# A change to a kernel

A Trainium2 kernel in raw Bass. Each change is traced through the code before it is run; then its result is given, and at the end why.

## The inputs

From the reference program:

~~~python
D_MODEL = 1024
BATCH = 1
SEQ = 1024
DEPTH = 1
MEM_LEN = 256
SB_HEADS = 8
SB_HEAD_DIM = D_MODEL // 16
SB_WIDTH = SB_HEADS * SB_HEAD_DIM
SB_BLOCK = 128
RET_HEADS = 4
RET_QK_DIM = D_MODEL // 8
RET_V_DIM = 2 * RET_QK_DIM
RET_QK_WIDTH = RET_HEADS * RET_QK_DIM
RET_V_WIDTH = RET_HEADS * RET_V_DIM
RET_CHUNK = 128
ROPE_BASE = 10000.0
N_BRANCHES = 2
OFF_SB_Q = 0
OFF_SB_K = OFF_SB_Q + SB_WIDTH
OFF_SB_V = OFF_SB_K + SB_WIDTH
OFF_RET_Q = OFF_SB_V + SB_WIDTH
OFF_RET_K = OFF_RET_Q + RET_QK_WIDTH
OFF_RET_V = OFF_RET_K + RET_QK_WIDTH
OFF_RET_G = OFF_RET_V + RET_V_WIDTH
OFF_GATE = OFF_RET_G + RET_V_WIDTH
IN_WIDTH = OFF_GATE + N_BRANCHES * D_MODEL
MEM_HEADS = 4
MEM_HEAD_DIM = D_MODEL // MEM_HEADS
FFN_HIDDEN = -(-8 * D_MODEL // (3 * 256)) * 256
DN_ALPHA = (2.0 * DEPTH) ** 0.25
DN_BETA = (8.0 * DEPTH) ** -0.25
LN_EPS = 1e-5
kernel_name = "hybrid_stickbreak_retention_deepnorm"
_drawn_inputs = setup_inputs
def setup_inputs(seed: int = 0) -> dict:
    key = jax.random.key(seed)
    ks = jax.random.split(key, 24)
    nrm = lambda k, shape: jax.random.normal(k, shape, jnp.float32)
    def dense(k, fan_in, fan_out, scale=1.0):
        return nrm(k, (DEPTH, fan_in, fan_out)) * (fan_in ** -0.5) * scale
    gain = lambda k: 1.0 + 0.02 * nrm(k, (DEPTH, D_MODEL))
    bias = lambda k, n: 0.02 * nrm(k, (DEPTH, n))
    col_scale = jnp.concatenate([
        jnp.ones((OFF_SB_V,), jnp.float32),
        jnp.full((SB_WIDTH,), DN_BETA, jnp.float32),
        jnp.ones((2 * RET_QK_WIDTH,), jnp.float32),
        jnp.full((RET_V_WIDTH,), DN_BETA, jnp.float32),
        jnp.ones((RET_V_WIDTH + N_BRANCHES * D_MODEL,), jnp.float32)])
    mem_kv_scale = jnp.concatenate([jnp.ones((D_MODEL,), jnp.float32),
                                    jnp.full((D_MODEL,), DN_BETA, jnp.float32)])
    return {
        "x": nrm(ks[0], (BATCH, SEQ, D_MODEL)),
        "mem": nrm(ks[1], (BATCH, MEM_LEN, D_MODEL)),
        "w_in": dense(ks[2], D_MODEL, IN_WIDTH) * col_scale,
        "b_gate": bias(ks[3], N_BRANCHES * D_MODEL),
        "w_sb_o": dense(ks[4], SB_WIDTH, D_MODEL),
        "w_ret_o": dense(ks[5], RET_V_WIDTH, D_MODEL),
        "w_mix_o": dense(ks[6], D_MODEL, D_MODEL, DN_BETA),
        "ln1_g": gain(ks[7]),
        "ln1_b": bias(ks[8], D_MODEL),
        "w_mem_q": dense(ks[9], D_MODEL, D_MODEL),
        "w_mem_kv": dense(ks[10], D_MODEL, 2 * D_MODEL) * mem_kv_scale,
        "w_mem_o": dense(ks[11], D_MODEL, D_MODEL, DN_BETA),
        "ln2_g": gain(ks[12]),
        "ln2_b": bias(ks[13], D_MODEL),
        "w_ffn_in": dense(ks[14], D_MODEL, 2 * FFN_HIDDEN, DN_BETA),
        "w_ffn_out": dense(ks[15], FFN_HIDDEN, D_MODEL, DN_BETA),
        "ln3_g": gain(ks[16]),
        "ln3_b": bias(ks[17], D_MODEL),
    }
def setup_inputs(seed=0):
    import zlib
    import numpy as np
    out = dict(_drawn_inputs(seed))
    spreads = {}
    factors = {'b_gate': 38.346,
     'ln1_g': 7.769,
     'ln1_b': 8.092,
     'ln2_g': 7.929,
     'ln2_b': 7.542,
     'ln3_g': 8.162,
     'ln3_b': 8.212}
    for name, (base, spread) in spreads.items():
        noise = np.random.default_rng([zlib.crc32(name.encode()), seed]).standard_normal(out[name].shape)
        drawn = base * np.exp(spread * noise) if base else spread * noise
        out[name] = __import__('jax').numpy.asarray(drawn.astype(out[name].dtype))
    for name, factor in factors.items():
        out[name] = (out[name] * factor).astype(out[name].dtype)
    return out
~~~

## The kernel

This version passes the check below. Parts that the changes do not touch are left out, as marked.

~~~python
from contextlib import ExitStack
import numpy as np
import concourse.bass as bass
from concourse import mybir
ALU = mybir.AluOpType
ACT = mybir.ActivationFunctionType
F32 = mybir.dt.float32
F32R = mybir.dt.float32r
AX_X = mybir.AxisListType.X
P = 128
D = 1024
SEQ = 1024
HALF = 512
# ... lines 14 to 59 left out
def f32(ap):
    return ap.bitcast(F32)
def half(hf):
    return slice(hf * HALF, (hf + 1) * HALF)
def layer_program(nc, xT, memT, stream8, params, rope, consts, ret_branch, mid_x, hidden_store, outT):
    ctx = ExitStack()
    with ctx:
        def sem(name):
            return ctx.enter_context(nc.semaphore(name))
        def sb(stack, name, shape, dt=F32):
            return stack.enter_context(nc.sbuf_tensor(name, shape, dt))
# ... lines 71 to 91 left out
            y_total, y_total_sq, y_mean2, y_rstd = (
                sb(st, n, [P, HALF]) for n in ("y_total", "y_total_sq", "y_mean2", "y_rstd"))
        acc = sb(ctx, "acc", [P, KT, SEQ])
        w_raw = sb(ctx, "w_raw", [P, 2, D])
        w_hi = [sb(ctx, f"w_hi{s}", [P, D], F32R) for s in range(2)]
        w_lo = [sb(ctx, f"w_lo{s}", [P, D], F32R) for s in range(2)]
        par = sb(ctx, "par", [P, 64])
        one = sb(ctx, "one", [P, 1])
        root_table = sb(ctx, "root_table", [P, 3])
        ident = sb(ctx, "ident", [P, P])
        causal = sb(ctx, "causal", [P, P])
        neg = sb(ctx, "neg", [P, P])
        ln_ones = sb(ctx, "ln_ones", [P, P], F32R)
        with ExitStack() as st:
            rq_hi, rq_lo = sb(st, "rq_hi", [P, SEQ], F32R), sb(st, "rq_lo", [P, SEQ], F32R)
            rk_hi, rk_lo = sb(st, "rk_hi", [P, SEQ], F32R), sb(st, "rk_lo", [P, SEQ], F32R)
            rv_hi, rv_lo = sb(st, "rv_hi", [P, QT, RET_V], F32R), sb(st, "rv_lo", [P, QT, RET_V], F32R)
            tmp_a, tmp_b = sb(st, "tmp_a", [P, SEQ]), sb(st, "tmp_b", [P, SEQ])
            with ExitStack() as s2:
                kt_hi, kt_lo = sb(s2, "kt_hi", [P, 4, P], F32R), sb(s2, "kt_lo", [P, 4, P], F32R)
                state_hi, state_lo = sb(s2, "state_hi", [P, RET_V], F32R), sb(s2, "state_lo", [P, RET_V], F32R)
            rope_sb = sb(st, "rope_sb", [P, 2, SEQ])
            rp_hi, rp_lo = sb(st, "rp_hi", [P, 2, HALF], F32R), sb(st, "rp_lo", [P, 2, HALF], F32R)
            ret_out = sb(st, "ret_out", [P, 2, HALF])
            rt_sum, rt_sq = sb(st, "rt_sum", [P, HALF]), sb(st, "rt_sq", [P, HALF])
            rt_sum_hi, rt_sum_lo, rt_sq_hi, rt_sq_lo = (
                sb(st, n, [P, HALF], F32R) for n in ("rt_sum_hi", "rt_sum_lo", "rt_sq_hi", "rt_sq_lo"))
            r_mean2, r_rstd = sb(st, "r_mean2", [P, HALF]), sb(st, "r_rstd", [P, HALF])
            silu_g = sb(st, "silu_g", [P, 2, SEQ])
            diag = sb(st, "diag", [P, P])
            ret_ones = sb(st, "ret_ones", [P, P], F32R)
        with ExitStack() as st:
            ret_hi, ret_lo = sb(st, "ret_hi", [P, KT, SEQ], F32R), sb(st, "ret_lo", [P, KT, SEQ], F32R)
            gate_ret = sb(st, "gate_ret", [P, 2, SEQ])
        with ExitStack() as st:
            sb_out = sb(st, "sb_out", [P, 4, SEQ])
            with ExitStack() as s2:
                stick_set(s2, 0)
                stick = sb(s2, "stick", [P, 2, SEQ + 1])
                wT_hi, wT_lo = sb(s2, "wT_hi", [P, 2, SEQ], F32R), sb(s2, "wT_lo", [P, 2, SEQ], F32R)
                vT = sb(s2, "vT", [P, SEQ])
            for pieces in (sq_hi, sq_lo, sk_hi, sk_lo, sv_hi, sv_lo, beta):
                pieces.reverse()
            gate_sb = sb(st, "gate_sb", [P, EARLY, SEQ])
            with ExitStack() as s2:
                sb(s2, "gap1", [P, SEQ])
                sbo_hi, sbo_lo = sb(s2, "sbo_hi", [P, 4, SEQ], F32R), sb(s2, "sbo_lo", [P, 4, SEQ], F32R)
                gate_late = sb(s2, "gate_late", [P, KT - EARLY, SEQ])
        with ExitStack() as st:
            a_hi, a_lo = [], []
            for hf in range(2):
# ... lines 143 to 149 stand in the diff
        with ExitStack() as st:
            t_hi, t_lo = {}, {}
            for j in (2, 3):
                t_hi[j], t_lo[j] = (sb(st, f"t{j}_{n}", [P, QUART, HALF], F32R) for n in ("hi", "lo"))
            with ExitStack() as s2:
                sums_c = sb(s2, "sums_c", [P, HALF])
            with ExitStack() as s2:
                sb(s2, "gap2", [P, HALF])
                early_hi, early_lo = sb(s2, "early_hi", [P, 4, HALF], F32R), sb(s2, "early_lo", [P, 4, HALF], F32R)
            h_raw = sb(st, "h_raw", [P, TURNS, HALF])
            with ExitStack() as s2:
                y_sq, y_t = sb(s2, "y_sq", [P, 4, HALF]), sb(s2, "y_t", [P, 2, HALF])
            h_hi, h_lo = sb(st, "h_hi", [P, TURNS, HALF], F32R), sb(st, "h_lo", [P, TURNS, HALF], F32R)
            w_next = sb(st, "w_next", [P, 2, D])
            sums_a = sb(st, "sums_a", [P, 3, HALF])
            with ExitStack() as s2:
                b12_hi, b12_lo = sb(s2, "b12_hi", [P, QUART, HALF], F32R), sb(s2, "b12_lo", [P, QUART, HALF], F32R)
            t_hi[4] = sb(st, "t4_hi", [P, QUART, HALF], F32R)
            t_lo[4] = sb(st, "t4_lo", [P, QUART, HALF], F32R)
            sums_b = sb(st, "sums_b", [P, 2, HALF])
        with ExitStack() as st:
            w_turns = sb(st, "w_turns", [P, 2, 2, D], F32R)
            far2_hi, far2_lo = sb(st, "far2_hi", [P, 4, HALF], F32R), sb(st, "far2_lo", [P, 4, HALF], F32R)
            sb(st, "gap3", [P, 13, HALF])
            far3_hi, far3_lo = sb(st, "far3_hi", [P, 2, HALF], F32R), sb(st, "far3_lo", [P, 2, HALF], F32R)
            w_sixth = sb(st, "w_sixth", [P, 2, D], F32R)
            y_total_hi, y_total_lo, y_total_sq_hi, y_total_sq_lo = (
                sb(st, n, [P, HALF], F32R) for n in ("y_total_hi", "y_total_lo", "y_total_sq_hi", "y_total_sq_lo"))
        with ExitStack() as st:
            ln_t = sb(st, "ln_t", [P, 4, HALF])
            mem_raw = sb(st, "mem_raw", [P, KT, MEM])
            mem_hi, mem_lo = sb(st, "mem_hi", [P, KT, MEM], F32R), sb(st, "mem_lo", [P, KT, MEM], F32R)
            mk_hi, mk_lo = sb(st, "mk_hi", [P, 2, MEM], F32R), sb(st, "mk_lo", [P, 2, MEM], F32R)
            mv_T = sb(st, "mv_T", [P, 2, MEM])
            mv_hi, mv_lo = sb(st, "mv_hi", [P, 2, MEM_DIM], F32R), sb(st, "mv_lo", [P, 2, MEM_DIM], F32R)
            with ExitStack() as s2:
                mq_hi, mq_lo = sb(s2, "mq_hi", [P, 2, SEQ], F32R), sb(s2, "mq_lo", [P, 2, SEQ], F32R)
                prob = [sb(s2, f"prob{hf}", [P, 4, MEM]) for hf in range(2)]
                pT_hi = [sb(s2, f"pT_hi{hf}", [P, 2, HALF], F32R) for hf in range(2)]
                pT_lo = [sb(s2, f"pT_lo{hf}", [P, 2, HALF], F32R) for hf in range(2)]
                neg_max, row_sum, inv_sum = ([sb(s2, f"{n}{hf}", [P, 4]) for hf in range(2)]
# ... lines 191 to 196 stand in the diff
        consts_loaded, consts_ready = sem("consts_loaded"), sem("consts_ready")
        x_loaded = [sem(f"x_loaded{k}") for k in range(KT)]
        x_hi_done, x_split = sem("x_hi_done"), sem("x_split")
        unit_ready = sem("unit_ready")
        unit_drained = [sem(f"unit_drained{s}") for s in range(2)]
        rope_loaded, rope_products, rotated, rot_hi, rot_split = (
            sem(n) for n in ("rope_loaded", "rope_products", "rotated", "rot_hi", "rot_split"))
        rv_hi_done = sem("rv_hi_done")
        rz_ready, rp_hi_done, diag_masked, diag_hi, diag_lo, rp_split = (
            sem(n) for n in ("rz_ready", "rp_hi_done", "diag_masked", "diag_hi", "diag_lo", "rp_split"))
        ret_copied, rt_added, rt_hi, rt_split, norm_ready = (
            sem(n) for n in ("ret_copied", "rt_added", "rt_hi", "rt_split", "norm_ready"))
        r_mean_sq, r_var, r_std, r_rstd_ready, ret_centered, ret_normed, ret_gated = (
            sem(n) for n in ("r_mean_sq", "r_var", "r_std", "r_rstd_ready", "ret_centered", "ret_normed", "ret_gated"))
        ret_hi_done, ret_split = sem("ret_hi_done"), sem("ret_split")
        stick_edge, fill_ready, fill_drained = sem("stick_edge"), sem("fill_ready"), sem("fill_drained")
        qk_hi, fill_hi, v_turned, sv_hi_done, sv_split, z_ready, z_masked, z_read, stick_scanned = (
            sem(n) for n in ("qk_hi", "fill_hi", "v_turned", "sv_hi_done", "sv_split", "z_ready", "z_masked", "z_read",
                             "stick_scanned"))
        acc_saved, acc_back = sem("acc_saved"), sem("acc_back")
        w_ready, wt_ready, wt_hi, wt_split, sbo_ready, sbo_stored = (
            sem(n) for n in ("w_ready", "wt_ready", "wt_hi", "wt_split", "sbo_ready", "sbo_stored"))
        sbo_hi_done, sbo_split, branch_summed = sem("sbo_hi_done"), sem("sbo_split"), sem("branch_summed")
        mem_loaded, mem_hi_done, mem_split = sem("mem_loaded"), sem("mem_hi_done"), sem("mem_split")
        mkq_hi, s_ready, max_ready, neg_ready, exp_done, inv_ready, prob_ready = (
            sem(n) for n in ("mkq_hi", "s_ready", "max_ready", "neg_ready", "exp_done", "inv_ready", "prob_ready"))
        turn_ready, turn_hi, turn_split = sem("turn_ready"), sem("turn_hi"), sem("turn_split")
        t_ready, t_hi_done, t_split_pool, t_split_dve, form_summed = (
            sem(n) for n in ("t_ready", "t_hi_done", "t_split_pool", "t_split_dve", "form_summed"))
        p1_held, u2_held, p5_held, u3_held, c11_done, c22_done, c21_done, c12_done = (
            sem(n) for n in ("p1_held", "u2_held", "p5_held", "u3_held", "c11_done", "c22_done", "c21_done", "c12_done"))
        mid_stored = [sem(f"mid_stored{j}") for j in range(2)]
        gate_ready, hidden_ready = sem("gate_ready"), sem("hidden_ready")
        hidden_stored = [sem(f"hidden_stored{j}") for j in range(2)]
        o_loaded, h_loaded = [sem(f"o_loaded{j}") for j in range(2)], x_loaded[1:1 + TURNS]
        pool_tiles = sem("pool_tiles")
        h_hi_done, h_split, tile_done = (sem(n) for n in ("h_hi_done", "h_split", "tile_done"))
        out_stored = (sem("out_stored"), *x_loaded[1 + TURNS:3 + TURNS])
        y_reloaded = (x_loaded[0], x_loaded[3 + TURNS])
        class Norm:
            def __init__(self, tag):
                (self.summed, self.squared, self.total_added, self.square_added, self.total_ready, self.total_hi,
                 self.total_split, self.sums_taken, self.mean_sq, self.var, self.std, self.inverted, self.centered,
                 self.scaled, self.a_hi, self.a_split, self.affine, self.hi, self.done) = (
                    sem(f"{tag}_{n}") for n in (
                        "summed", "squared", "total_added", "square_added", "total_ready", "total_hi",
                        "total_split", "sums_taken", "mean_sq", "var", "std", "inverted", "centered",
                        "scaled", "a_hi", "a_split", "affine", "hi", "done"))
        n1, n2 = Norm("n1"), Norm("n2")
        def raw(p):
            return w_next if p % 2 else w_raw
        def sum_slot(n):
            return sums_a[:, n % 5, :] if n % 5 < 3 else sums_b[:, n % 5 - 3, :]
        def turn_slot(n, j):
            if j == 3:
                return acc[:, QUART + TURN_ORDER[n], half(0)]
# ... lines 253 to 322 left out
        def _(sp):
# ... lines 324 to 367 left out
            for q in range(2 * KT):
# ... lines 369 to 373 left out
                sp.dma_start(mid_x[k][:, half(hf)], acc[:, k, half(hf)]).then_inc(mid_stored[hf], 16)
# ... lines 375 to 406 left out
        def _(pool):
# ... lines 408 to 435 left out
            def normed_part_lo(q):
# ... lines 437 to 439 left out
                pool.tensor_tensor(lo, acc[:, k, half(hf)], f32(hi), ALU.subtract).then_inc(n2.done, 1)
# ... lines 441 to 446 left out
            def out_lo(m):
                w = out_width(m)
                hi, lo = (part[:, 0:w] for part in out_weight(m))
# ... lines 450 to 515 left out
        def _(pe):
# ... lines 517 to 559 left out
            with pe.Fori(0, RET_HEADS) as h:
# ... lines 561 to 577 left out
                def turn_keys():
                    pe.wait_ge(ret_centered, h * 2)
                    for part, keys in enumerate((rk_hi, rk_lo)):
                        for b in range(4):
                            x = pe.transpose(aux[:, 2 + part, b * P:(b + 1) * P], f32(keys[:, b * P:(b + 1) * P]), ident[:])
# ... lines 583 to 723 left out
                    x.then_inc(sbo_ready, 1)
            def fill(use, ks):
                kind, c, hf = fill_use(use)
                s = c % 2
                for k in ks:
                    wk = slice(k * P, (k + 1) * P)
                    if k == 0:
                        pe.wait_ge(fill_drained, use)
                        if hf == 0:
                            pe.wait_ge(w_split, c + 1)
                    x = pe.matmul(aux[:, 3, :], w_hi[s][:, wk], x_lo[:, k, half(hf)], start=(k == 0), stop=False,
                                  skip_group_check=True)
                    if k == 0 and hf == 0:
                        x.then_inc(chunk_started, 1)
                    pe.matmul(aux[:, 3, :], w_hi[s][:, wk], x_hi[:, k, half(hf)], start=False, stop=False,
                              skip_group_check=True)
                    x = pe.matmul(aux[:, 3, :], w_lo[s][:, wk], x_hi[:, k, half(hf)], start=False, stop=(k == KT - 1),
                                  skip_group_check=True)
                    if k == KT - 1:
                        x.then_inc(fill_ready, 1)
            for g in range(STEPS + 1):
                p, qt = divmod(g, QT)
                if g:
                    turn_w(g - 1, 0)
                if g < STEPS:
                    logits(g)
                    fill(*fill_slot(g, 0))
                if g:
                    turn_w(g - 1, 1)
                    if p and qt == 1:
                        turn_next_v(p)
                        fill(*fill_slot(g, 1))
                        sb_values(g - 1, 0)
                    else:
                        sb_values(g - 1, 0)
                        if g < STEPS:
                            fill(*fill_slot(g, 1))
                    sb_values(g - 1, 1)
                else:
                    fill(*fill_slot(g, 1))
            pe.wait_ge(z_read, 2 * STEPS)
            for k in range(4):
                u = free_unit(U_GSB, 0, 0, k)
                project(CH_GSB + k, (CH_GSB + k) % 2, halves(u), x_hi, x_lo).then_inc(unit_ready, 1)
            for hf in range(2):
                u = free_unit(U_GSB, 0, 0, 4 + hf)
                project(CH_GSB + 4, CH_GSB % 2, [(u[:, half(hf)], half(hf))], x_hi, x_lo, begins=hf == 0
                        ).then_inc(unit_ready, 1)
            for n in range(KT):
                u = free_unit(U_GSB, 0, 0, 6 + n)
                c = CH_GSB + 5 + n // 2
                project(c, c % 2, halves(u), sbo_hi, sbo_lo, kts=4, w0=4 * (n % 2),
# ... lines 776 to 782 stand in the diff
                            pe.wait_ge(m.total_hi, 2 * hf + b + 1)
                        x = pe.matmul(aux[:, 2 * b + hf, :], ln_ones[:], t[:], start=part == 0, stop=part == 1,
                                      skip_group_check=True)
                x.then_inc(m.sums_taken, 1)
            def residual(m, chunk, first):
                def tiles(q, ks, **how):
                    hf = q // KT
                    return project(chunk + q, q % 2, [(residual_bank(q), slice(0, HALF))], a_hi[hf], a_lo[hf], ks=ks,
                                   arrived=None if q % KT > 1 else (m.a_hi, m.a_split), before=hf * KT, **how)
                for q in range(2):
                    pe.wait_ge(unit_drained[q], first // 2)
                    tiles(q, range(KT - 2), begins=q == 0)
                for q in range(2):
                    tiles(q, range(KT - 2, KT), begins=q == 1).then_inc(unit_ready, 1)
                for q in range(2, 2 * KT):
                    pe.wait_ge(unit_drained[q % 2], first // 2 + max(0, q // 2 - 1))
                    tiles(q, range(KT)).then_inc(unit_ready, 1)
                    if q == KT:
                        sums(m, 0)
            residual(n1, CH_MIX, U_MIX)
            def mem_chunk(h, c, u, j, begins=True):
                return project(h * 6 + (CH_MEM + c), c % 2, [(u[:, j * HALF:j * HALF + MEM], slice(0, MEM))],
                               mem_hi, mem_lo, begins=begins)
            def mem_queries(h, c, u):
                project(h * 6 + (CH_MEM + c), c % 2, halves(u), x_hi, x_lo).then_inc(unit_ready, 1)
            def first_queries(c, u, hf):
                return project(CH_MEM + 4 + c, c, [(u[:, half(hf)], half(hf))], x_hi, x_lo, arrived=(n1.hi, n1.done),
                               before=hf * KT, begins=c == hf)
            def turn_mem_v():
                for dt in range(2):
                    for mt in range(2):
                        t = pe.transpose(aux[:, mt, dt * P:(dt + 1) * P], mv_T[:, dt, mt * P:(mt + 1) * P], ident[:])
                t.then_inc(turn_ready, 1)
            def mem_head(h, more):
                base = U_MEM + 4
                def scores(hf, ends_chunk=False):
                    for dt in range(2):
                        pe.wait_ge(mkq_hi, h * 3 + (2 + dt))
                        for part, (q_part, k_part) in enumerate(((mq_hi, mk_hi), (mq_hi, mk_lo), (mq_lo, mk_hi))):
                            if part == 2:
                                pe.wait_ge(unit_drained[dt], h * 3 + (U_MEM // 2 + 2))
                            for tt in range(4):
                                tok = slice((hf * 4 + tt) * P, (hf * 4 + tt + 1) * P)
                                x = pe.matmul(aux[:, 2 * hf + tt // 2, tt % 2 * MEM:(tt % 2 + 1) * MEM],
                                              q_part[:, dt, tok], k_part[:, dt, :], start=dt == part == 0 and tt % 2 == 0,
                                              stop=dt == 1 and part == 2, skip_group_check=True)
                                if ends_chunk and tt == dt == part == 0:
                                    x.then_inc(chunk_started, 1)
                    x.then_inc(s_ready, 1)
                def turn_p(hf):
                    pe.wait_ge(prob_ready, h * 2 + (hf + 1))
                    for tt in range(4):
# ... lines 835 to 991 left out
            def y_stats(s):
                n = SECTIONS[s][1]
                for part in range(2):
                    if part:
                        pe.wait_ge(n2.total_split, 2 + s + 1)
                    for j, t in enumerate(((y_total_hi, y_total_lo)[part], (y_total_sq_hi, y_total_sq_lo)[part])):
                        if not part:
                            pe.wait_ge(n2.total_hi, 4 + 2 * s + j + 1)
                        x = pe.matmul(stat_bank(s, j), ln_ones[:], t[:, 0:n], start=part == 0, stop=part == 1,
                                      skip_group_check=True)
                x.then_inc(n2.sums_taken, 1)
            def out_product(bank, cols, m, w, r, k):
                hi, lo = (part[:, w] for part in out_weight(m))
                hh, hl = (part[:, cols] for part in h_parts(r))
# ... lines 1006 to 1061 left out
        def _(act):
            for k in range(KT):
                act.dma_start(acc[:, k, :], xT[k * P:(k + 1) * P, :]).then_inc(x_loaded[k], 16)
            for k in range(KT):
                act.wait_ge(x_loaded[k], 16)
                act.activation(x_hi[:, k, :], acc[:, k, :], ACT.Copy).then_inc(x_hi_done, 1)
# ... lines 1068 to 1129 left out
            for k in range(KT):
                act.wait_ge(ret_gated, max(k + 1, 2 * RET_HEADS - 2))
                act.activation(ret_hi[:, k, :], acc[:, k, :], ACT.Copy).then_inc(ret_hi_done, 1)
# ... lines 1133 to 1139 left out
            def save_branch(n):
                act.wait_ge(unit_drained[n == KT - 1], U_GRET // 2 + (KT if n == KT - 1 else n + 2))
                act.dma_start(ret_branch[n], acc[:, n, :]).then_inc(acc_saved, 16)
# ... lines 1143 to 1182 left out
            act.wait_ge(acc_saved, 16 * KT)
            for g in range(STEPS + 1):
                p, qt = divmod(g, QT)
                if g:
                    split_w(g - 1, 0)
                if g < STEPS:
                    read_z(g, 0)
                if g:
                    split_w(g - 1, 1)
                if p and qt == 1:
                    act.wait_ge(v_turned, p)
                    act.activation(sv_hi[p % 2][:], aux[:, 0:2, :].rearrange("p b (t d) -> p (b t) d", d=P), ACT.Copy
                                   ).then_inc(sv_hi_done, 1)
                if g < STEPS:
                    read_z(g, 1)
                    if g in FILL_ENDS:
                        drain_fill(FILL_ENDS[g])
                if g and g % 2 == 0:
                    pair, two = (g - 1) // QT, (g - 1) % QT // 2
                    act.wait_ge(sbo_ready, g // 2)
                    for hd in range(2):
                        act.activation(sb_out[hd * SB_DIM:(hd + 1) * SB_DIM, pair, two * 2 * P:(two + 1) * 2 * P],
                                       aux[0:SB_DIM, 2, hd * 2 * P:(hd + 1) * 2 * P], ACT.Copy).then_inc(sbo_stored, 1)
            act.wait_ge(sbo_stored, 8 * SB_PAIRS)
            for n in range(KT):
                act.dma_start(acc[:, n, :], ret_branch[n]).then_inc(acc_back, 16)
            for k in range(4):
                act.wait_ge(sbo_stored, 8 * SB_PAIRS)
                act.activation(sbo_hi[:, k, :], sb_out[:, k, :], ACT.Copy).then_inc(sbo_hi_done, 1)
            for j in range(4):
                n = EARLY + j
                act.wait_ge(unit_ready, U_GSB + j + 1)
                act.activation(gate_late[:, j, :], unit[:, j % 2, :], ACT.Sigmoid, bias=par[:, 48 + n:49 + n]
                               ).then_inc(unit_drained[j % 2], 1)
            for hf in range(2):
                act.wait_ge(unit_ready, U_GSB + 5 + hf)
                act.activation(gate_late[:, 4, half(hf)], unit[:, hf, half(hf)], ACT.Sigmoid, bias=par[:, 55:56]
                               ).then_inc(unit_drained[hf], 1)
            def split_a(m, hf, k):
                act.activation(a_hi[hf][:, k, :], acc[:, k, half(hf)], ACT.Copy).then_inc(m.a_hi, 1)
            def single_hi(c):
                act.wait_ge(w_loaded[c % 2], (c // 2 + 1) * 16)
                act.wait_ge(chunk_started, c)
                act.activation(w_hi[c % 2][:], w_raw[:, c % 2, :], ACT.Copy).then_inc(w_hi_done, 1)
            def square_of(m, q):
                hf, n = divmod(q, KT)
                act.wait_ge(m.summed, q + 1)
                if q > 1:
                    act.wait_ge(m.square_added, ADDS * hf + (max(1, n - 2) if n > 1 else n - 1))
                act.activation(square[:, n % 2, :], acc[:, n, half(hf)], ACT.Square).then_inc(m.squared, 1)
            def total_hi_parts(m, hf):
# ... lines 1234 to 1242 stand in the diff
                    act.wait_ge(m.inverted, hf)
                act.activation(ln_mean2[:], aux[:, hf, :], ACT.Square).then_inc(m.mean_sq, 1)
            def root(m, hf):
                act.wait_ge(m.var, hf + 1)
                act.activation(ln_mean2[:], ln_rstd[:], ACT.Sqrt).then_inc(m.std, 1)
            def beside_residual(m, which, chunk, last_chunk, tile, others):
                for q in range(1, 2 * KT):
                    if chunk + q + 1 <= last_chunk:
                        single_hi(chunk + q + 1)
                    if q <= KT // 2:
                        split_a(m, 1, 2 * q - 2)
                        split_a(m, 1, 2 * q - 1)
                    if q == KT - 1:
                        act.activation(root_table[:, which:which + 1], one[:], ACT.Sqrt)
                    square_of(m, q - 1)
                    if q == KT:
                        total_hi_parts(m, 0)
                    if q == KT + 1:
                        mean_square(m, 0)
                        root(m, 0)
                    for k in TILES_BESIDE.get(q - 1, ()):
                        tile(k)
                    if q in others:
                        others[q]()
            def normed_tile(q):
                hf, k = divmod(q, KT)
                act.wait_ge(n1.scaled, q + 1)
                act.activation(ln_t[:, q % 4, :], ln_t[:, q % 4, :], ACT.Identity, scale=par[:, k:k + 1],
                               bias=par[:, 8 + k:9 + k]).then_inc(n1.affine, 1)
                act.wait_ge(n1.affine, q + 1)
                act.activation(x_hi[:, k, half(hf)], ln_t[:, q % 4, :], ACT.Copy).then_inc(n1.hi, 1)
            for k in range(KT):
                act.wait_ge(branch_summed, k + 1)
                split_a(n1, 0, k)
            def load_memory():
                act.dma_start(mem_raw[:], memT.rearrange("(a p) t -> p a t", p=P)).then_inc(mem_loaded, 16)
            def split_memory():
                act.wait_ge(mem_loaded, 16)
                for k in range(0, KT, 4):
                    act.activation(mem_hi[:, k:k + 4, :], mem_raw[:, k:k + 4, :], ACT.Copy).then_inc(mem_hi_done, 4)
            beside_residual(n1, 0, CH_MIX, CH_MEM, normed_tile, {KT: load_memory, 2 * KT - 1: split_memory})
            def mem_unit(s):
                return unit[:, s, :].rearrange("p (a t) -> p a t", a=2)[:, :, 0:MEM]
            def keys(h, k):
                act.wait_ge(unit_ready, h * XU + k)
                act.activation(mk_hi[:], mem_unit(0), ACT.Copy, scale=MEM_DIM ** -0.5).then_inc(mkq_hi, 1)
            def mem_values(h, k, s):
                act.wait_ge(unit_ready, h * XU + k)
                act.activation(mv_T[:], mem_unit(s), ACT.Copy).then_inc(unit_drained[s], 1)
            def queries_and_v(h, k):
                act.wait_ge(unit_ready, h * XU + k)
# ... lines 1294 to 1298 left out
            def mem_head(h, more):
# ... lines 1300 to 1310 left out
                def store(hf, k):
                    act.wait_ge(unit_ready, h * XU + (base + k))
                    r = acc[:, bass.ds(h * 2, 2), hf * HALF:(hf + 1) * HALF] if more else \
                        acc[:, 2 * h:2 * h + 2, hf * HALF:(hf + 1) * HALF]
# ... lines 1315 to 1372 left out
            def normed_part(q):
                hf, k = divmod(q, KT)
                act.wait_ge(n2.scaled, q + 1)
                act.activation(acc[:, k, half(hf)], ln_t[:, q % 4, :], ACT.Identity, scale=par[:, 16 + k:17 + k],
                               bias=par[:, 24 + k:25 + k]).then_inc(n2.affine, 1)
                act.wait_ge(n2.affine, q + 1)
                act.activation(normed_x(hf, k)[0], acc[:, k, half(hf)], ACT.Copy).then_inc(n2.hi, 1)
# ... lines 1380 to 1491 left out
            def y_total_hi_parts(s):
                n = SECTIONS[s][1]
                for j, (hi, total_) in enumerate(((y_total_hi, y_total), (y_total_sq_hi, y_total_sq))):
# ... lines 1495 to 1500 left out
                    act.activation(hi[:, 0:n], total_[:, section(s)], ACT.Copy).then_inc(n2.total_hi, 1)
# ... lines 1502 to 1553 left out
        def _(dve):
            dve.memset(f32(ret_ones[:]), 1.0 / RET_V).then_inc(consts_ready, 1)
            dve.memset(f32(ln_ones[:]), 1.0 / D)
            for k in range(KT):
                dve.wait_ge(x_hi_done, k + 1)
                dve.tensor_tensor(x_lo[:, k, :], acc[:, k, :], f32(x_hi[:, k, :]), ALU.subtract).then_inc(x_split, 1)
# ... lines 1560 to 1562 left out
            with dve.Fori(0, RET_HEADS) as h:
                def ready(k):
                    dve.wait_ge(unit_ready, h * RU + (U_RET + k + 1))
                for w in range(2):
# ... lines 1567 to 1578 left out
                    dve.tensor_tensor(tmp_a[:], tmp_a[:], tmp_b[:], ALU.add).then_inc(rotated, 1)
# ... lines 1580 to 1586 left out
                def add_blocks(hf):
                    dve.wait_ge(ret_copied, h * 2 + (hf + 1))
                    dve.wait_ge(rt_split, h * 2 + hf)
                    dve.tensor_tensor(rt_sum[:], head_out(hf)[:, 0, :], head_out(hf)[:, 1, :], ALU.add).then_inc(rt_added, 1)
                    dve.wait_ge(unit_drained[(7 + hf) % 2], h * 5 + (4 + hf))
                    dve.tensor_tensor(rt_sq[:], tmp_b[:, 0:HALF], tmp_b[:, HALF:SEQ], ALU.add).then_inc(rt_added, 1)
# ... lines 1593 to 1602 left out
                def center(hf):
# ... lines 1604 to 1606 left out
                    dve.scalar_tensor_tensor(out=r_rstd[:], in0=aux[:, head_bank(hf, 1), :], scalar=EPS, in1=r_mean2[:],
                                             op0=ALU.add, op1=ALU.subtract).then_inc(r_var, 1)
# ... lines 1609 to 1611 left out
                def scale(hf):
# ... lines 1613 to 1617 left out
                    dve.tensor_tensor(acc[:, bass.ds(h * 2, 2), hf * HALF:(hf + 1) * HALF], head_out(hf),
# ... lines 1619 to 1654 left out
                for e in range(2):
                    r = acc[:, bass.ds(h * 2 + e, 1), :].rearrange("p a t -> p (a t)")
                    dve.tensor_tensor(r, r, silu_g[:, e, :], ALU.mult).then_inc(ret_gated, 1)
            for k in range(KT):
                dve.wait_ge(ret_hi_done, k + 1)
                dve.tensor_tensor(ret_lo[:, k, :], acc[:, k, :], f32(ret_hi[:, k, :]), ALU.subtract).then_inc(ret_split, 1)
            for n in range(KT):
# ... lines 1662 to 1667 left out
                dve.tensor_tensor(acc[:, n, :], unit[:, j, :], gate_ret[:, n % 2, :], ALU.mult).then_inc(unit_drained[j], 1)
# ... lines 1669 to 1678 left out
            def mask_z(g):
                n = (g % QT + 1) * P
                dve.wait_ge(z_ready, 2 * g + 2)
                dve.tensor_tensor(unit[:, :, n - P:n], unit[:, :, n - P:n], neg[:, None, :].to_broadcast([P, 2, P]),
                                  ALU.add).then_inc(z_masked, 2)
# ... lines 1684 to 1710 left out
                if g < STEPS:
                    mask_z(g)
                    scan(g, 0)
                if g:
                    split_w(g - 1, 1)
                if p and qt == 1:
                    dve.wait_ge(sv_hi_done, p + 1)
                    dve.tensor_tensor(sv_lo[p % 2][:], aux[:, 0:2, :].rearrange("p b (t d) -> p (b t) d", d=P),
                                      f32(sv_hi[p % 2][:]), ALU.subtract).then_inc(sv_split, 1)
                if g < STEPS:
                    scan(g, 1)
                    if g in FILL_ENDS:
                        drain_fill(FILL_ENDS[g])
            dve.wait_ge(acc_back, 16 * KT)
            for k in range(4):
                dve.wait_ge(sbo_hi_done, k + 1)
                dve.tensor_tensor(sbo_lo[:, k, :], sb_out[:, k, :], f32(sbo_hi[:, k, :]), ALU.subtract
                                  ).then_inc(sbo_split, 1)
            def add_branch(n):
                j = n % 2
                dve.wait_ge(unit_ready, U_GSB + 6 + n + 1)
                if n < EARLY:
                    dve.wait_ge(fill_drained, FILLS)
                    gate = gate_sb[:, n, :]
                else:
                    dve.wait_ge(unit_drained[0], U_GSB // 2 + 3)
                    dve.wait_ge(unit_drained[1], U_GSB // 2 + 3)
                    gate = gate_late[:, n - EARLY, :]
                dve.tensor_tensor(gate, gate, unit[:, j, :], ALU.mult).then_inc(unit_drained[j], 1)
                dve.wait_ge(unit_drained[j], U_GSB // 2 + 4 + n // 2)
                dve.tensor_tensor(acc[:, n, :], acc[:, n, :], gate, ALU.add).then_inc(branch_summed, 1)
            def split_a(m, hf, k):
                dve.wait_ge(m.a_hi, hf * KT + k + 1)
                dve.tensor_tensor(a_lo[hf][:, k, :], acc[:, k, half(hf)], f32(a_hi[hf][:, k, :]), ALU.subtract
                                  ).then_inc(m.a_split, 1)
            for n in range(KT):
                add_branch(n)
                if n:
                    split_a(n1, 0, n - 1)
            split_a(n1, 0, KT - 1)
            def residual(m, first, q):
                hf, n = divmod(q, KT)
                r = acc[:, n, half(hf)]
                dve.wait_ge(unit_ready, first + q + 1)
                dve.scalar_tensor_tensor(out=r, in0=f32(x_hi[:, n, half(hf)]), scalar=ALPHA, in1=residual_bank(q),
                                         op0=ALU.mult, op1=ALU.add).then_inc(unit_drained[q % 2], 1)
                dve.wait_ge(unit_drained[q % 2], first // 2 + q // 2 + 1)
                dve.scalar_tensor_tensor(out=r, in0=f32(x_lo[:, n, half(hf)]), scalar=ALPHA, in1=r, op0=ALU.mult,
                                         op1=ALU.add).then_inc(m.summed, 1)
                if n == 0:
                    return
# ... lines 1762 to 1779 stand in the diff
                dve.scalar_tensor_tensor(out=ln_rstd[:], in0=aux[:, 2 + hf, :], scalar=EPS, in1=ln_mean2[:],
                                         op0=ALU.add, op1=ALU.subtract).then_inc(m.var, 1)
            def invert(m, hf):
                dve.wait_ge(m.std, hf + 1)
                dve.reciprocal(ln_rstd[:], ln_mean2[:]).then_inc(m.inverted, 1)
            def center(m, q, freed):
                hf, k = divmod(q, KT)
                if q >= 4:
                    dve.wait_ge(freed, q - 3)
                dve.tensor_tensor(ln_t[:, q % 4, :], acc[:, k, half(hf)], aux[:, hf, :], ALU.subtract
                                  ).then_inc(m.centered, 1)
            def scale(m, q):
                dve.wait_ge(m.inverted, q // KT + 1)
                dve.wait_ge(m.centered, q + 1)
                dve.tensor_tensor(ln_t[:, q % 4, :], ln_t[:, q % 4, :], ln_rstd[:], ALU.mult).then_inc(m.scaled, 1)
            def residual_halves(m, first, freed):
                for q in range(2 * KT):
                    residual(m, first, q)
                    if q < KT // 2:
                        split_a(m, 1, 2 * q)
                        split_a(m, 1, 2 * q + 1)
                    if q == KT - 1:
                        total_lo_parts(m, 0)
                    if q == KT:
                        variance(m, 0)
                        invert(m, 0)
                    for k in TILES_BESIDE.get(q, ()):
                        center(m, k, freed)
                    for k in TILES_BESIDE.get(q, ()):
                        scale(m, k)
                    if q == 2 * KT - 2 and m is n1:
                        for k in range(0, KT, 4):
                            dve.wait_ge(mem_hi_done, k + 4)
                            dve.tensor_tensor(mem_lo[:, k:k + 4, :], mem_raw[:, k:k + 4, :], f32(mem_hi[:, k:k + 4, :]),
                                              ALU.subtract).then_inc(mem_split, 4)
                total_lo_parts(m, 1)
            def second_norm(m, freed):
                variance(m, 1)
                for q in range(KT, KT + 2):
                    center(m, q, freed)
                invert(m, 1)
                for q in range(KT, 2 * KT):
                    scale(m, q)
                    if q + 2 < 2 * KT:
                        center(m, q + 2, freed)
            residual_halves(n1, U_MIX, n1.done)
            def keys(h):
                dve.wait_ge(mkq_hi, h * 3 + 1)
                dve.scalar_tensor_tensor(out=mk_lo[:], in0=unit[:, 0, :].rearrange("p (a t) -> p a t", a=2)[:, :, 0:MEM],
                                         scalar=MEM_DIM ** -0.5, in1=f32(mk_hi[:]), op0=ALU.mult, op1=ALU.subtract
                                         ).then_inc(unit_drained[0], 1)
# ... lines 1831 to 1887 left out
            def turn(n):
                k = TURN_ORDER[n]
                dve.wait_ge(n2.affine, KT + QUART + k + 1)
                b11, b21, b12, b22 = (acc[:, k + QUART * row, half(hf)] for hf in range(2) for row in range(2))
# ... lines 1892 to 1913 left out
            def weight_sum(p, j):
# ... lines 1915 to 1927 left out
                out, l, r, op = ((s1, a21, a22, ALU.add), (s2, s1, a11, ALU.subtract),
# ... lines 1929 to 1954 left out
            def sum_c11(p):
# ... lines 1956 to 1958 left out
                dve.tensor_tensor(gated[:, half(0)], held[:, 0, :], product_bank(p, A12), ALU.add).then_inc(c11_done, 1)
            def sum_c22(p):
# ... lines 1961 to 1965 left out
                dve.tensor_tensor(hidden[:, p % 2, half(1)], held[:, 2, :], product_bank(p, S3), ALU.add
# ... lines 1967 to 1972 left out
            def sum_c12(p):
# ... lines 1974 to 1976 left out
                dve.tensor_tensor(gated[:, half(1)], held[:, 1, :], product_bank(p, S4), ALU.add).then_inc(c12_done, 1)
# ... lines 1978 to 2008 left out
            def y_sum(j, o, bank, cols):
# ... lines 2010 to 2012 left out
                dve.scalar_tensor_tensor(out=r, in0=r, scalar=ALPHA, in1=bank[:, 0:cols.stop - cols.start], op0=ALU.mult,
                                         op1=ALU.add).then_inc(n2.summed, 1)
            def y_add(j, o, cols):
# ... lines 2016 to 2020 left out
                dve.tensor_tensor(y_total[:, cols], l, y_acc[:, o, cols], ALU.add
# ... lines 2022 to 2026 left out
                x = dve.tensor_tensor(y_total_sq[:, cols], l, y_sq[:, j % 4, 0:n], ALU.add)
                x.then_inc(n2.square_added, 2 if o == 1 else 1)
            def y_total_lo_parts(s):
                n = SECTIONS[s][1]
                for j, (hi, lo, total_) in enumerate(((y_total_hi, y_total_lo, y_total),
                                                      (y_total_sq_hi, y_total_sq_lo, y_total_sq))):
                    dve.wait_ge(n2.total_hi, 4 + 2 * s + j + 1)
                    x = dve.tensor_tensor(lo[:, 0:n], total_[:, section(s)], f32(hi[:, 0:n]), ALU.subtract)
                x.then_inc(n2.total_split, 1)
            def y_variance(s):
                n = SECTIONS[s][1]
                dve.wait_ge(n2.mean_sq, (3, 4, 6)[s])
                dve.scalar_tensor_tensor(out=y_rstd[:, 0:n], in0=stat_bank(s, 1), scalar=EPS, in1=y_mean2[:, 0:n],
                                         op0=ALU.add, op1=ALU.subtract).then_inc(n2.var, 1)
# ... lines 2041 to 2159 left out
    half = RET_QK // 2
# ... lines 2161 to 2197 left out
~~~

## The check

Each version is built for the chip and then run in the instruction-level simulator with its race detector on. The run must end, and the outputs must be finite and agree with the reference within bounds. A version can fail by a data race, a semaphore race, a deadlock, NaN or inf, wrong values, a read of memory that it has not written, or a refusal by the build. The simulator fills memory that was never written with NaN and refuses most reads of bytes that still belong to an earlier tile.

## Change 1, to the kernel above

~~~diff
--- before.py
+++ after.py
@@ -143,7 +143,7 @@
                 a_hi.append(sb(st, f"a_hi{hf}", [P, KT, HALF], F32R))
                 a_lo.append(sb(st, f"a_lo{hf}", [P, KT, HALF], F32R))
             square = sb(st, "square", [P, 2, HALF])
-            total, total_sq = sb(st, "total", [P, HALF]), sb(st, "total_sq", [P, HALF])
+            sb(st, "gap4", [P, 2, HALF])
             total_hi, total_lo, total_sq_hi, total_sq_lo = (
                 sb(st, n, [P, HALF], F32R) for n in ("total_hi", "total_lo", "total_sq_hi", "total_sq_lo"))
             ln_mean2, ln_rstd = sb(st, "ln_mean2", [P, HALF]), sb(st, "ln_rstd", [P, HALF])
@@ -191,6 +191,7 @@
                                              for n in ("neg_max", "row_sum", "inv_sum"))
         unit = ctx.enter_context(nc.psum_tensor("unit", [P, 2, SEQ], F32))
         aux = ctx.enter_context(nc.psum_tensor("aux", [P, 4, HALF], F32))
+        total, total_sq = aux[:, 1, :], aux[:, 3, :]
         w_loaded = [sem(f"w_loaded{s}") for s in range(2)]
         w_hi_done, w_split, chunk_started = sem("w_hi_done"), sem("w_split"), sem("chunk_started")
         one_ready = sem("one_ready")
@@ -776,7 +777,7 @@
                         arrived=(sbo_hi_done, sbo_split)).then_inc(unit_ready, 1)
             def sums(m, hf):
                 for part in range(2):
-                    if part:
+                    if part or hf:
                         pe.wait_ge(m.total_split, hf + 1)
                     for b, t in enumerate(((total_hi, total_lo)[part], (total_sq_hi, total_sq_lo)[part])):
                         if not part:
@@ -1234,9 +1235,9 @@
                 if hf:
                     act.wait_ge(m.sums_taken, hf)
                 act.wait_ge(m.total_added, ADDS * (hf + 1))
-                act.activation(total_hi[:], total[:], ACT.Copy).then_inc(m.total_hi, 1)
+                act.activation(total_hi[:], total, ACT.Copy).then_inc(m.total_hi, 1)
                 act.wait_ge(m.square_added, ADDS * (hf + 1))
-                act.activation(total_sq_hi[:], total_sq[:], ACT.Copy).then_inc(m.total_hi, 1)
+                act.activation(total_sq_hi[:], total_sq, ACT.Copy).then_inc(m.total_hi, 1)
             def mean_square(m, hf):
                 act.wait_ge(m.sums_taken, hf + 1)
                 if hf:
@@ -1762,18 +1763,18 @@
                 dve.wait_ge(m.summed, q + 1)
                 if n > 1:
                     dve.wait_ge(m.total_added, ADDS * hf + n - 1)
-                dve.tensor_tensor(total[:], acc[:, 0, half(hf)] if n == 1 else total[:], r, ALU.add
+                dve.tensor_tensor(total, acc[:, 0, half(hf)] if n == 1 else total, r, ALU.add
                                   ).then_inc(m.total_added, 1)
                 dve.wait_ge(m.squared, q + 1)
                 if n > 1:
                     dve.wait_ge(m.square_added, ADDS * hf + n - 1)
-                dve.tensor_tensor(total_sq[:], square[:, 0, :] if n == 1 else total_sq[:], square[:, n % 2, :], ALU.add
+                dve.tensor_tensor(total_sq, square[:, 0, :] if n == 1 else total_sq, square[:, n % 2, :], ALU.add
                                   ).then_inc(m.square_added, 1)
             def total_lo_parts(m, hf):
                 dve.wait_ge(m.total_hi, 2 * hf + 1)
-                dve.tensor_tensor(total_lo[:], total[:], f32(total_hi[:]), ALU.subtract)
+                dve.tensor_tensor(total_lo[:], total, f32(total_hi[:]), ALU.subtract)
                 dve.wait_ge(m.total_hi, 2 * hf + 2)
-                dve.tensor_tensor(total_sq_lo[:], total_sq[:], f32(total_sq_hi[:]), ALU.subtract
+                dve.tensor_tensor(total_sq_lo[:], total_sq, f32(total_sq_hi[:]), ALU.subtract
                                   ).then_inc(m.total_split, 1)
             def variance(m, hf):
                 dve.wait_ge(m.mean_sq, hf + 1)
~~~

### Trace

1. The diff, in order.
 - SBUF: `total` and `total_sq` (two [P, HALF] F32) give way to `gap4` [P, 2, HALF].
 - PSUM: `total, total_sq = aux[:, 1, :], aux[:, 3, :]`, defined after `aux`.
 - PE `sums`: `if part:` becomes `if part or hf:` before `pe.wait_ge(m.total_split, hf + 1)`.
 - ACT `total_hi_parts`: the two Copy inputs are now PSUM slices.
 - DVE adds and `total_lo_parts`: the same operations on the PSUM slices. No increment changes.

2. Space and names. The old pair took 2 x 512 x 4 = 4096 bytes per partition, and `gap4` takes 4096, so later SBUF addresses stay put. No bank is added: `unit` is 4 banks and `aux` is 4, eight in all. Each slice is 512 fp32, exactly one bank.

3. Operand legality. `dve.tensor_tensor(total, ... total, r, ALU.add)` has at most one PSUM input, since `r` is in `acc`. The square add takes `square` from SBUF plus `total_sq`; at n = 1 both inputs are SBUF. `total_lo_parts` takes PSUM minus SBUF `total_hi`. The Trainium skill's PSUM page allows one PSUM tensor input per VectorE instruction and 4-byte writes from it; all writes here are F32. ScalarE may read PSUM. The printed uses on these names are ACT and DVE only, so GpSimd is not involved.

4. First write before first read. In half 0 (q = 1, n = 1) the write is `acc[:, 0, half(0)] + r`, which does not read the slice. At q = 2, `total_added >= ADDS*0 + 1` orders the read after that write, and at q = 7 the wait is for 6. ADDS must be the 7 adds per half, since n = 0 returns early. At q = 9 (half 1) n = 1 again overwrites, so no stale mean or score enters. The same holds for `total_sq` through `square_added`.

5. Does PE write bank 1 or 3 while the sums build? Half 0: `sums(m, 0)` writes `aux[:, 2 * b + hf]`, banks 0 and 2. It is issued after tile q = 8, while DVE may be adding half 1 into banks 1 and 3. The banks differ, so no collision arises. Residual tiles go to `residual_bank(q)`, whose definition is left out. The wait `first // 2 + max(0, q // 2 - 1)` on two semaphores gives four outputs in flight, matching the four `unit` banks, and `aux` 0 and 2 already hold half 0's statistics, so the count fits `unit`.

6. Half 1: `sums(m, 1)` writes bank 1 for b = 0 and bank 3 for b = 1, exactly where the sources of `total_lo` sit. In the old order the first matmul of part 0 needed only `total_hi >= 3`, at which point DVE could still be reading `total` for its low part. Now hf = 1 makes part 0 wait `total_split >= 2`. That increment sits on the last low-part subtraction, after the bank 1 subtraction on the same FIFO engine. That DVE instruction itself waited `total_hi >= 4`, so both ACT reads have completed. The overwrite of both banks is therefore closed.

7. Could the added wait form a cycle? `total_split` = 2 needs DVE `total_lo_parts(m, 1)`, which needs `total_hi` 3 and 4 from ACT. ACT needs `sums_taken >= 1` from `sums(m, 0)`, issued earlier on PE, and `2 * ADDS` adds. The adds need residual tiles up to q = 15, also issued before. Part 1 already carried this wait, and between part 0 and part 1 PE gives out nothing that anyone needs. No cycle.

8. ACT against DVE on one bank. At half 0's end ACT reads bank 1 after `total_added >= 7`; DVE may then be writing the last `total_sq` in bank 3, another bank. ACT reads bank 3 after `square_added >= 7`, while DVE reads bank 1 for `total_lo`, ordered after `total_hi >= 1`. DVE reads bank 3 after `total_hi >= 2`. The next DVE write of bank 1, at q = 9, follows `total_lo_parts(m, 0)` at q = 7, which waited for both ACT reads. `mean_square(m, 0)` on ACT reads bank 0, and `variance(m, 0)` reads bank 2, neither touched by the adds.

9. Statistics of half 1. ACT `mean_square(m, 1)` reads bank 1 only after `sums_taken >= 2`. DVE's next access to banks 1 and 3 is `variance(m, 1)` on bank 3 after `mean_sq`, then `center` on bank 1. `start=part == 0` makes the first matmul overwrite, so the totals left in the bank do not add in. Half 0's `center` calls beside the residual use `aux[:, 0, :]`, still intact.

10. What used banks 1 and 3 before n1? `fill` used bank 3; `add_branch` waits `fill_drained >= FILLS` for n < EARLY before any n1 add. The turned values in `aux[:, 0:2]` are read by ACT and by DVE itself. ACT's reads precede `acc_back` and the `a_hi` copies in its order, and the first residual tile needs those copies, so DVE's `unit_ready` wait carries them.

11. Before n2 the scores use all four banks, and the last head's second half is the late one. Is it done before q = 1 of residual n2? ACT's store of the second half must stand before `beside_residual`, which splits half 1, and PE's readers of the turned probabilities precede the residual on PE. DVE's own reads precede in its FIFO and are likely carried by its `unit_ready` wait. Parts of `mem_head` are left out, so this rests on the printed order.

12. Between `residual(...)` and `sums(m, 1)` some PE lines are left out. A PE write to bank 1 there, such as `turn_mem_v` (it writes `aux[:, mt]`, mt = 0, 1), would destroy the live total. The printed lines place none there; `first_queries` goes to a unit `u`. This is the residual uncertainty.

13. Weighing. The riskiest new access is PE's overwrite of banks 1 and 3 in `sums(m, 1)`, and `if part or hf:` with `total_split >= 2` closes it. The bank parity of half 0, the overwrite at n = 1 and the operand rules also hold. The forecast is a pass, with the unseen PE order after the residual as the chief doubt.

Verdict before the run: it passes the check (chance of passing: 83 in 100).

### Result

The version passed the check.

## Why change 1 passed

A near version failed with a data race:

~~~text
PsumBankConflict: PSUM bank conflict (core 0): PE WRITE(aux) and the earlier DVE READ(aux) both use PSUM bank 5, partitions 0-31, and nothing orders them: the earlier instruction is DVE instruction #589 and engine PE is only synchronized with DVE instructions through #587.
Prior Instruction I-14337 : DVE TensorTensor wait:S[n1_total_hi]>=3 out=[dt.float32r@total_lo_set:[[512, 128], [1, 512]]] in=[dt.float32@aux_set+512:[[2048, 128], [1, 512]], dt.float32@total_hi_set:[[512, 128], [1, 512]]] op=AluOpType.subtract 
[cut]
~~~

From that version to this one:

~~~diff
--- before.py
+++ after.py
@@ -778,5 +778,5 @@
             def sums(m, hf):
                 for part in range(2):
-                    if part:
+                    if part or hf:
                         pe.wait_ge(m.total_split, hf + 1)
                     for b, t in enumerate(((total_hi, total_lo)[part], (total_sq_hi, total_sq_lo)[part])):
~~~

The riskiest point is `sums(m, 1)`. Its matmuls write `aux[:, 2 * b + hf, :]`, which for hf = 1 is `aux` 1 and 3, where `total` and `total_sq` now live. Their high parts are matmul inputs while DVE still derives `total_lo` from the same banks.

The near version let part 0 begin on `total_hi` alone. The message names that pair: a PE write and the DVE subtraction waiting `n1_total_hi >= 3`, reading `dt.float32@aux_set+512`, in bank 5. `unit` fills four banks, so if `aux` follows it, bank 5 is `aux` 1. PE was ordered with DVE only through #587, and the read is #589.

`if part or hf:` makes part 0 wait `total_split >= 2`. Both low-part reads are then over: the increment sits on the second subtraction, behind the first in VectorE's FIFO. That subtraction waited for `total_hi >= 4`, so ACT's two copies are complete too.

For hf = 0 no early wait is needed: the matmuls write `aux` 0 and 2. In the kernel before the change, the sums lay in SBUF, so no PE write could meet these reads.

The deciding rule is the Trainium skill's PSUM page: two engines must not access one bank and quadrant at once. The checker's message enforces it.

On a chip. No chip run of this version is shown, and a pass in the simulator leaves that open.

The trace in hindsight. The forecast was right. Step 6 decided it: it names the overwrite of `aux` 1 and 3, the insufficient `total_hi >= 3`, and the wait for `total_split >= 2` that closes it. The near run shows that very pair. One clause of step 5 is false: while `sums(m, 0)` runs, DVE cannot be adding half 1 into banks 1 and 3. Its first such add is at q = 9 and needs `unit_ready` from tile q = 9, which PE issues after `sums(m, 0)`. The step's conclusion, that half 0 has no collision, stands. 

Step 5 rested on the unprinted `residual_bank`, step 11 on left-out parts of `mem_head` and the n2 call, and step 12 on unprinted PE lines before `sums(m, 1)`. For the simulated program, the pass settles these doubts: nothing there conflicts with or destroys the live totals. Step 7's claim of no cycle is borne out as well.

To carry over. When running sums move from SBUF into a PSUM bank that later receives the matmuls made from them, check that the first matmul into that bank waits for the last engine read of the old sums, not just for the parts it takes as input.
